# A change to a kernel

A Trainium2 kernel in raw Bass. Each change is traced through the code before it is run; then its result is given, and at the end why.

## The inputs

From the reference program:

~~~python
D_MODEL = 1024
BATCH = 1
SEQ = 128
DEPTH = 2
DEC_BATCH = 1
DEC_SEQ = 512
PAST_LEN = 128
GRID_W = 64
N_MIXERS = 2
N_DA = (DEPTH + 1) // 2
N_ML = DEPTH // 2
DA_HEADS = 8
DA_DK = 64
DA_DV = 2 * DA_DK
DA_QK = DA_HEADS * 2 * DA_DK
DA_V = DA_HEADS * DA_DV
ML_HEADS = 4
ML_DK = D_MODEL // 2 // ML_HEADS
ML_DV = D_MODEL // ML_HEADS
ML_QK = ML_HEADS * ML_DK
ML_V = ML_HEADS * ML_DV
ML_GATES = 2 * 2 * ML_HEADS
ML_IN = 2 * ML_QK + 2 * ML_V + ML_GATES
ML_CHUNK = 64
CONV_W = 3
D_FF = 2816
Q_BLOCK = 128
ROPE_THETA = 10000.0
ALPHA = (2 * DEPTH) ** 0.25
BETA = (8 * DEPTH) ** -0.25
EPS = 1e-5
kernel_name = 'hybrid_diffattn_mlstm_dit_step'
~~~

The reference program's inputs, by name, type and shape:

~~~text
x_prompt: float32 [1, 128, 1024]
x_sample: float32 [1, 512, 1024]
c: float32 [1, 1024]
cache_k: float32 [1, 1, 128, 8, 2, 64]
cache_v: float32 [1, 1, 128, 8, 128]
state_C: float32 [1, 1, 2, 4, 128, 256]
state_n: float32 [1, 1, 2, 4, 128]
state_m: float32 [1, 1, 2, 4]
c_ctx: float32 [1024]
ada_w: float32 [2, 1024, 6144]
ada_b: float32 [2, 6144]
ln_g: float32 [2, 2, 1024]
ln_b: float32 [2, 2, 1024]
da_w_qkv: float32 [1, 1024, 3072]
da_lam: float32 [1, 4, 64]
da_subln: float32 [1, 128]
da_w_o: float32 [1, 1024, 1024]
ml_w_in: float32 [1, 1024, 3088]
ml_conv_w: float32 [1, 3, 1024]
ml_conv_b: float32 [1, 1024]
ml_b_gate: float32 [1, 16]
ml_norm_w: float32 [1, 4, 256]
ml_w_out: float32 [1, 1024, 1024]
ffn_w_up: float32 [2, 1024, 5632]
ffn_conv_w: float32 [2, 3, 5632]
ffn_conv_b: float32 [2, 5632]
ffn_w_down: float32 [2, 2816, 1024]
~~~

## The kernel

This version passes the check below. Parts that the changes do not touch are left out, as marked.

~~~python
import math
from contextlib import ExitStack
import numpy as np
import concourse.bass as bass
from concourse import mybir
F32 = mybir.dt.float32
F32R = mybir.dt.float32r
ALU = mybir.AluOpType
ACT = mybir.ActivationFunctionType
AX = mybir.AxisListType
P = 128
D = 1024
KT = D // P
CTX, LAT = 128, 512
PAST = 128
C0, L0 = 0, CTX
TP = CTX + LAT
HALF = TP // 2
DFF = 2816
GH = DFF // P // 2
WMAX = GH * P
DA_HEADS, DK = 8, 64
ML_HEADS, MDK, MDV = 4, 128, 256
# ... lines 24 to 28 left out
QSCALE = DK ** -0.5
KSCALE = MDK ** -0.5
# ... lines 31 to 39 left out
PAD = 30
# ... lines 41 to 48 left out
V_MNW = V_SUB + 1
V_N0 = V_MNW + KT
V_M0 = V_N0 + 2 * ML_HEADS
V_BG = V_M0 + 2 * ML_HEADS
V_LAM = V_BG + 16
V_COND = V_LAM + 4 * DK
NV = V_COND + 2 * KT
# ... lines 56 to 65 left out
CUT = 6
# ... lines 67 to 76 left out
def _turn_uses():
    order = []
    for h in range(DA_HEADS):
# ... lines 80 to 86 left out
        if h:
            order.append(("r", h - 1))
    order += [("t", 5 * DA_HEADS - 1), ("r", DA_HEADS - 1)]
# ... lines 90 to 95 stand in the diff
    if what == "k":
# ... lines 97 to 100 left out
GR = 36
G_MAX, G_E0, G_MIN, G_WS = 0, 5, 10, 15
ABS_ROWS, A_ROWS, MAX_ROWS = 1, 2, 3
def _ml_uses():
    order = [("a", 0), ("a", 1), ("g", 0)]
    for h in range(ML_HEADS):
        if h:
            order.append(("t", 5 * h - 1))
        order += [("k", h), ("t", 5 * h)]
        if h:
            order.append(("c", h - 1))
        order.append(("t", 5 * h + 1))
        if h:
            order.append(("s", h - 1))
        order += [("n", h), ("t", 5 * h + 2), ("t", 5 * h + 3)]
    order += [("t", 5 * ML_HEADS - 1), ("c", ML_HEADS - 1), ("s", ML_HEADS - 1)]
    return {u: n for n, u in enumerate(order)}
MUSE = _ml_uses()
def _ml_unit(what, h):
# ... lines 120 to 128 left out
def hybrid_step(nc, a, o):
    ctx = ExitStack()
    with ctx:
        def sb(name, shape, dt=F32, scope=ctx):
            return scope.enter_context(nc.sbuf_tensor(name, shape, dt))
        def ps(name, shape, scope=ctx):
            return scope.enter_context(nc.psum_tensor(name, shape, F32))
        def sem(name):
            return ctx.enter_context(nc.semaphore(name))
        X = sb("X", [P, KT, TP])
# ... lines 139 to 143 left out
        vec = sb("vec", [P, NV])
        ident = sb("ident", [P, P])
        ones = sb("ones", [P, P])
        mean_w = sb("mean_w", [P, P])
        cond = sb("cond", [P, KT, 2])
# ... lines 149 to 161 left out
        h32 = [h32t[:, k, :] for k in range(2)]
# ... lines 163 to 186 left out
        with ExitStack() as s:
            O32 = sb("O32", [P, KT, TP], F32, s)
            v32 = sb("v32", [P, TP], F32, s)
            KW = TP + PAST
            KW = TP + PAST
# ... lines 192 to 213 left out
            lam = sb("lam", [P, 8], F32, s)
            lamp = sb("lamp", [P, 2, DK], F32, s)
        with ExitStack() as s:
# ... lines 217 to 242 stand in the diff
            mdn = sb("mdn", [P, 12], F32, s)
            Ar = sb("Ar", [P, TP], F32, s)
            hO = sb("hO", [P, 2, TP], F32, s)
            sig = sb("sig", [P, 2, TP], F32, s)
# ... lines 247 to 253 stand in the diff
            def decay(d, c0, c1):
                return spread[:, d, d * P + c0:d * P + c1]
# ... lines 256 to 276 left out
        with ExitStack() as s:
            mS = ps("mS", [P, 2, 512], s)
            mT = ps("mT", [P, 2, 512], s)
# ... lines 280 to 295 left out
        fw_used, frow_copied, frow_turned = sem("fw_used"), sem("frow_copied"), sem("frow_turned")
        mods_ready = sem("mods_ready")
        lw_landed = [sem(f"lw_landed{k}") for k in range(5)]
        lw_used, lrow_copied, lrow_turned, lmods_ready = (
            sem(n) for n in ("lw_used", "lrow_copied", "lrow_turned", "lmods_ready"))
        mur_ready, side_ready = sem("mur_ready"), sem("side_ready")
# ... lines 302 to 308 stand in the diff
            sem(n) for n in ("mu_done", "musq_ready", "sq_ready", "ss_ready", "va_done", "var_ready", "rstd_ready",
                             "rstd_psum", "xn_ready"))
        half_done, half_added, sx_half, ss_half, hh_hi, hh_lo = (
            sem(n) for n in ("half_done", "half_added", "sx_half", "ss_half", "hh_hi", "hh_lo"))
# ... lines 313 to 319 stand in the diff
        roped, qk_hi, qk_ready, v_hi = (sem(n) for n in ("roped", "qk_hi", "qk_ready", "v_hi"))
        kv_out = [sem("k_out"), sem("v_out")]
        ck_split, sc_part = sem("ck_split"), sem("sc_part")
# ... lines 323 to 335 stand in the diff
            return slice(c * HALF, (c + 1) * HALF)
# ... lines 337 to 481 left out
        def _(pool):
# ... lines 483 to 508 left out
            def out_split(base, n, width, first):
                for i in range(first, KT):
                    k = i % 2
                    c0 = CUT * P if i == first == 2 else 0
# ... lines 513 to 615 left out
        def _(pe):
            mm = nc.tensor.matmul
# ... lines 618 to 744 left out
            def ffn(layer, base, n):
                for half in range(2):
# ... lines 747 to 787 left out
                    else:
# ... lines 789 to 795 stand in the diff
            kept = condp[:, :, :].rearrange("p a b -> p (a b)")
            for _ in range(WARM):
                mm(pspare[:, 0, 0:KT * (PAD + 32)], ones[:, :], kept, start=True, stop=True)
            def qkv(v, ks):
                tile(v // 2, v % 2, ks)
            def scores(h, st):
# ... lines 802 to 806 left out
                if i == 4:
                    pe.wait_ge(qk_ready, 2 * h + 2)
                    spans = [(0, C0, C0 + CTX, 0), (640, C0, C0 + CTX, 1)]
                    q0 = C0
                else:
                    spans = [(512, L0 + 512, KW, 0), (0, L0, L0 + 512, 0), (1024, L0 + 384, KW, 1), (640, L0, L0 + 384, 1)]
# ... lines 813 to 997 left out
            flatT = mT[:, :, :].rearrange("p a b -> p (a b)")
            flatO = mO[:, :, :].rearrange("p a b -> p (a b)")
            def m_wait(use):
                if MUSE[use] > 0:
                    pe.wait_ge(mt_free, MUSE[use])
# ... lines 1003 to 1018 left out
            def gate_tables():
# ... lines 1020 to 1026 left out
                nc.tensor.transpose(flatT[:, 64 * G_WS:64 * G_WS + GR], gr[1][:, C0:C0 + CTX], ident[0:GR, 0:GR]).then_inc(mt_full, 1)
            def m_scores(h, st):
                i = QT[st]
                if st == 0:
                    pe.wait_ge(mk_ready, h + 1)
# ... lines 1032 to 1038 stand in the diff
                last.then_inc(ms_done, 1)
# ... lines 1040 to 1046 stand in the diff
                pe.wait_ge(pj_copied, MCOP + _ml_unit(f"v{w}", h) + 1)
                if w:
                    pe.wait_ge(mv_lo, 2 * h + 1)
                elif h > 0:
                    pe.wait_ge(mo_free, 3 * h)
                v = (h32 if h else hOt)[w]
                for c in range(5):
                    col = L0 + c * P if c < 4 else C0
# ... lines 1055 to 1068 stand in the diff
                    dv = slice(w * P, (w + 1) * P)
# ... lines 1070 to 1077 stand in the diff
                                      stop=(c == len(terms) - 1 and n == 2))
                last.then_inc(mo_full, 1)
            def m_states(h):
                pe.wait_ge(mt_free, MUSE["k", h] + 1)
                m_wait(("n", h))
# ... lines 1083 to 1099 left out
            def m_head(h):
# ... lines 1101 to 1146 left out
                early(1, range(0, 3))
# ... lines 1148 to 1153 stand in the diff
                    m_scores(h, 3)
# ... lines 1155 to 1171 left out
                else:
# ... lines 1173 to 1179 left out
                    m_turn(h, 3)
# ... lines 1181 to 1187 stand in the diff
                    last.then_inc(g_done, 1)
# ... lines 1189 to 1196 left out
        def _(act):
            fn = nc.scalar.activation
# ... lines 1199 to 1303 left out
            def ffn(layer, base):
                for half in range(2):
# ... lines 1306 to 1350 left out
                        acc_tiles(b, 2 * layer + 1, WMAX)
# ... lines 1352 to 1358 stand in the diff
                    last = fn(Hh[:, j, t0:t1], X[:, j, t0:t1], ACT.Identity, scale=la[:, j, m:m + 1], bias=lb[:, j, m:m + 1])
# ... lines 1360 to 1370 left out
            def exps(h, st):
# ... lines 1372 to 1374 left out
                for m in range(2):
                    last = fn(pr[idx % 2][:, m, 0:w], psS[:, 640 * m:640 * m + w], ACT.Exp, bias=sm[:, 2 + m:3 + m],
                              scale=QSCALE, accum_out=sm[:, 4 + m:5 + m])
# ... lines 1378 to 1464 left out
            def last_head(h):
# ... lines 1466 to 1483 left out
                turned(h, 3)
# ... lines 1485 to 1492 stand in the diff
            act.wait_ge(w_hi, 3)
# ... lines 1494 to 1507 left out
            acc_tiles(U_WO, 0, D, parted=True)
# ... lines 1509 to 1518 stand in the diff
            evac(U_MLIN // 2, 0, sx[:, :])
            act.wait_ge(g_done, 1)
            fn(gr[0], mT[0:GR, :, 0:HALF], ACT.Identity, bias=gbias[0:GR, :])
            fn(gr[1], mT[64:64 + GR, :, 0:HALF], ACT.Identity, bias=gbias[64:64 + GR, :]).then_inc(g_copied, 1)
            flat = mT[:, :, :].rearrange("p a b -> p (a b)")
# ... lines 1524 to 1530 left out
            def m_exps(h, st):
                n, i = 5 * h + st, QT[st]
                if n > 0:
                    act.wait_ge(ma_ready, n)
                if st == 0:
                    act.wait_ge(gq_ready, 1)
                    if h:
                        act.wait_ge(masked, 2 * h)
                    else:
# ... lines 1540 to 1550 stand in the diff
                act.wait_ge(mt_full, MUSE["a", 2 * h + d] + 1)
                nc.scalar.copy(decay(d, 0, 3 * P), flat[:, d * P:d * P + 3 * P]).then_inc(ab_ready, 1)
# ... lines 1553 to 1559 left out
            def m_rows_out():
                act.wait_ge(gate_steps, A_ROWS)
                for d in range(2):
                    act.dma_start(decay_rows[ML_HEADS * d:ML_HEADS * (d + 1), :], Ar[32 * d:32 * d + ML_HEADS, :]).then_inc(spread_in, 16)
            def m_turned(h, st):
                i = QT[st]
                act.wait_ge(mt_full, MUSE["t", 5 * h + st] + 1)
                if i == 4:
# ... lines 1568 to 1574 stand in the diff
                    act.wait_ge(mout_done, h)
                at, w = (C0, P) if part == 0 else (L0 + (part - 1) * 2 * P, 2 * P)
                nc.scalar.copy(hO[:, :, at:at + w], mO[:, :, 0:w]).then_inc(mo_free, 1)
            def m_silu(h, w):
                act.wait_ge(mconv, 2 * h + w + 1)
                fn(h32[w][:, :], h32[w][:, :], ACT.Silu).then_inc(msilu, 1)
            def m_q_hi(h):
                if h > 0:
                    act.wait_ge(ms_done, 5 * h)
                act.wait_ge(msilu, 2 * h + 1)
                nc.scalar.copy(mQh[:, :], h32[0][:, :]).then_inc(mq_hi, 1)
            def m_k_hi(h):
# ... lines 1587 to 1593 stand in the diff
                nc.scalar.copy(vc[:, w * P:(w + 1) * P], t[:, 4, :])
                nc.scalar.copy(mVh[:, :, w * P:(w + 1) * P], t).then_inc(mv_hi, 1)
            def m_load_c(h):
# ... lines 1597 to 1606 stand in the diff
                for d in range(2):
                    act.dma_start(o["state_C"][4 * d + h], cst[:, d, :]).then_inc(c_out, 16)
            def m_squares(h):
                act.wait_ge(mt_free, MUSE["c", h] + 1)
                fn(ss[:, :], hO[:, 0, :], ACT.Square)
                fn(rs[:, :, :].rearrange("p a b -> p (a b)"), hO[:, 1, :], ACT.Square).then_inc(msq_ready, 1)
# ... lines 1613 to 1626 left out
            def m_head(h):
                prev, last = h > 0, h + 1 == ML_HEADS
                def early(w):
                    if last:
                        mevac(f"o{w}", h, h32[w][:, :])
                    else:
                        act.wait_ge(mconv, 2 * h + 2 + w)
# ... lines 1634 to 1644 stand in the diff
                    m_turned(h, 0)
# ... lines 1646 to 1652 left out
                    m_rstd(h - 1)
# ... lines 1654 to 1659 stand in the diff
                    m_c_hi(h)
                    m_exps(h, 2)
                    early(0)
# ... lines 1663 to 1668 stand in the diff
                    early(1)
                    output_hi(O32m, mout_done, range(0, 4), per=2)
# ... lines 1671 to 1680 left out
                else:
# ... lines 1682 to 1691 left out
                        mevac("o0", h, sig[:, 0, :])
# ... lines 1693 to 1705 stand in the diff
            act.wait_ge(mconv, 1)
            evac(U_MLIN // 2, 1, sx[:, :], pairs=2)
            act.wait_ge(gate_steps, ABS_ROWS)
            fn(gr[2], gr[2], ACT.Exp, scale=-1.0)
            act.drain()
            fn(gr[2], gr[2], ACT.Ln, bias=1.0).then_inc(ln_ready, 1)
# ... lines 1712 to 1720 left out
            gate_exps()
# ... lines 1722 to 1727 stand in the diff
                act.wait_ge(mlast_done, w + 1)
                nc.scalar.copy(Hh[:, KT - 2 + w, :], O32m[:, KT - 2 + w, :]).then_inc(h_hi, 1)
            act.wait_ge(c_out, 32 * ML_HEADS)
# ... lines 1731 to 1735 left out
        def _(dve):
            tt, ts, stt = nc.vector.tensor_tensor, nc.vector.tensor_scalar, nc.vector.scalar_tensor_tensor
# ... lines 1738 to 1765 left out
            def copy_last():
                dve.wait_ge(lw_used, 4 * (NB - NP))
                nc.vector.tensor_copy(v32[:, L0:L0 + LAT], lrow).then_inc(lrow_copied, 1)
            def copy_block(half):
                dve.wait_ge(fw_used, 4 * RUN * (half + 1))
                nc.vector.tensor_copy(frow[:, :], pfrow[:, :]).then_inc(frow_copied, 1)
# ... lines 1772 to 1779 stand in the diff
                for m in range(2):
                    ts(la[:, :, m], b_scale, 1.0, None, ALU.add)
# ... lines 1782 to 1843 left out
            def layer_norm(n, base, gate, third=None):
# ... lines 1845 to 1879 left out
                def scale(j, i):
# ... lines 1881 to 2015 left out
# ... lines 2016 to 2024 stand in the diff
                dve.wait_ge(sc_done, 5 * h + st + 1)
                w = CTX if st == 0 else LAT + PAST
# ... lines 2027 to 2029 left out
                ts(sm[:, 2:4], sm[:, 0:2], -QSCALE, None, ALU.mult).then_inc(nmax_ready, 1)
# ... lines 2031 to 2156 left out
            def gate_columns():
# ... lines 2158 to 2161 left out
                for r, c in GCOL:
                    stt(out=gtmp[r:r + 4, :], in0=vec[r:r + 4, V_BG + c:V_BG + c + 4], scalar=1.0, in1=ident[r:r + 4, r:r + 4],
                        op0=ALU.mult, op1=ALU.mult, accum_out=gbias[r:r + 4, :])
                dve.drain()
# ... lines 2166 to 2182 stand in the diff
            dve.wait_ge(tri_in, 16)
            ts(mKh[:, TP:TP + P], ident[:, :], 1.0, None, ALU.mult)
            ts(mKl[:, TP:TP + P], ident[:, :], 0.0, None, ALU.mult)
            flat = mT[:, :, :].rearrange("p a b -> p (a b)")
            scan = nc.vector.tensor_tensor_scan
            lat, ctx_ = slice(L0, L0 + LAT), slice(C0, C0 + CTX)
            lat_rev, ctx_rev = slice(L0 + LAT - 1, L0 - 1, -1), slice(C0 + CTX - 1, None, -1)
            back = slice(32, GR)
            def gate_rows():
# ... lines 2192 to 2203 left out
                for span, rev in ((lat, lat_rev), (ctx_, ctx_rev)):
                    scan(O32m[back, 2, rev], ones[back, 0:1].to_broadcast([4, span.stop - span.start]), O32m[back, 0, rev], 0.0,
                         ALU.mult, ALU.add)
                dve.drain()
# ... lines 2208 to 2220 stand in the diff
                    last = tt(mst[r, :], O32m[r, 3, c:c + 1], O32m[r, 2, c:c + 1], ALU.add)
                last.then_inc(gate_steps, 1)
                dve.drain()
            def gate_tables():
                dve.wait_ge(mt_full, MUSE["g", 0] + 1)
# ... lines 2226 to 2230 left out
            def m_mask(h, d):
# ... lines 2232 to 2234 left out
                else:
                    dve.wait_ge(ab_ready, d + 1)
                t = (spread[:, d, :] if h else flat[:, 0:5 * P]).rearrange("p (i k) -> p i k", i=5)
                tt(am[:, d, :].rearrange("p (i k) -> p i k", i=5), t, trm[:, d, None, :].to_broadcast([P, 5, P]),
                   ALU.add).then_inc(masked if h else mt_free, 1)
            def m_combine(h, st):
# ... lines 2241 to 2254 stand in the diff
                    dve.drain()
                stt(out=mdn[:, 4:6], in0=mdn[:, 0:2], scalar=-1.0, in1=mdn[:, 0:2], op0=ALU.mult, op1=ALU.max)
# ... lines 2257 to 2261 left out
                if n > 0:
                    p = MUSE["t", n - 1]
                    dve.wait_ge(mt_full, p + 1)
                if i < 4:
# ... lines 2266 to 2275 stand in the diff
                    op1=ALU.add).then_inc(ma_ready, 1)
            def m_turned(h, st):
                i = QT[st]
                dve.wait_ge(mat_hi, 5 * h + st + 1)
                if i == 4:
# ... lines 2281 to 2287 stand in the diff
                if h > 1:
                    dve.wait_ge(mv_full, 2 * (h - 1) + w + 1)
                elif h == 1 and w == 1:
                    dve.wait_ge(mt_full, MUSE["k", 0] + 1)
                c = h32[w]
                tap = [col(V_MCW + KT * t + 4 * w + h) for t in range(3)]
                conv(c, sx, tap, col(V_MCB + 4 * w + h)).then_inc(mconv, 1)
            def m_q_lo(h):
                dve.wait_ge(mq_hi, 2 * h + 1)
                tt(mQl[:, :], h32[0][:, :], mQh[:, :].bitcast(F32), ALU.subtract)
# ... lines 2298 to 2304 stand in the diff
                t = mO[:, :, :].rearrange("p a b -> p (a b)")[:, 0:5 * P].rearrange("p (c q) -> p c q", c=5)
# ... lines 2306 to 2317 stand in the diff
                    x = hO[:, w, :].rearrange("p (a b) -> p a b", a=2)
                    last = stt(out=x, in0=mT[:, :, 0:HALF], scalar=-1.0 / MDV, in1=x, op0=ALU.mult, op1=ALU.add)
                last.then_inc(mt_free, 1)
            def last_centre(h):
                dve.wait_ge(mt_full, MUSE["c", h] + 1)
# ... lines 2323 to 2336 left out
            def m_final(h):
# ... lines 2338 to 2345 left out
                last.then_inc(mout_done, 1)
            def m_head(h):
                prev, last = h > 0, h + 1 == ML_HEADS
# ... lines 2349 to 2354 stand in the diff
                    m_c_lo(h)
# ... lines 2356 to 2358 left out
                    m_centre(h - 1)
# ... lines 2360 to 2365 stand in the diff
                    m_v_lo(h, 1)
                    m_turned(h, 0)
                    m_combine(h, 1)
                    m_c_lo(h)
                m_turned(h, 1)
# ... lines 2371 to 2378 stand in the diff
                    m_conv(h + 1, 1)
# ... lines 2380 to 2388 left out
            m_mask(0, 0)
# ... lines 2390 to 2395 stand in the diff
            last_centre(ML_HEADS - 1)
# ... lines 2397 to 2428 left out
def _layout(x):
# ... lines 2430 to 2434 left out
    order = [[t for j in range(h * GH, (h + 1) * GH) for t in (j, 2 * GH + j)] for h in range(2)]
# ... lines 2436 to 2438 left out
    vec = [cols(x["ada_b"])] + [cols(x["ln_g"]), cols(x["ln_b"])]
# ... lines 2440 to 2482 left out
~~~

## The check

Each version is built for the chip and then run in the instruction-level simulator with its race detector on. The run must end, and the outputs must be finite and agree with the reference within bounds. A version can fail by a data race, a semaphore race, a deadlock, NaN or inf, wrong values, a read of memory that it has not written, or a refusal by the build. The simulator fills memory that was never written with NaN and refuses most reads of bytes that still belong to an earlier tile.

## Change 1, to the kernel above

~~~diff
--- before.py
+++ after.py
@@ -90,6 +90,8 @@
     return {u: n for n, u in enumerate(order)}
 USE = _turn_uses()
 QT = (4, 0, 1, 2, 3)
+HL = LAT // 2
+NC = TP + P
 def _qkv_unit(what, h):
     if what == "q":
         return 3 * h - 1 if h else 0
@@ -217,26 +219,32 @@
             O32m = sb("O32m", [P, KT, TP], F32, s)
             mQh = sb("mQh", [P, TP], F32R, s)
             mQl = sb("mQl", [P, TP], F32R, s)
-            mKh = sb("mKh", [P, TP + P + 2], F32R, s)
-            mKl = sb("mKl", [P, TP + P + 2], F32R, s)
+            mKh = sb("mKh", [P, NC + 4], F32R, s)
+            mKl = sb("mKl", [P, NC + 4], F32R, s)
             mVh = sb("mVh", [P, 5, MDV], F32R, s)
             mVl = sb("mVl", [P, 5, MDV], F32R, s)
-            mCh = sb("mCh", [P, 2, MDV], F32R, s)
-            mCl = sb("mCl", [P, 2, MDV], F32R, s)
-            mAh = sb("mAh", [P, 6, 2 * P], F32R, s)
-            mAl = sb("mAl", [P, 6, 2 * P], F32R, s)
+            mCh = sb("mCh", [P, 4, MDV], F32R, s)
+            mCl = sb("mCl", [P, 4, MDV], F32R, s)
+            mAh = sb("mAh", [P, 4, 2 * P], F32R, s)
+            mAl = sb("mAl", [P, 4, 2 * P], F32R, s)
             mAph = sb("mAph", [P, P], F32R, s)
             mApl = sb("mApl", [P, P], F32R, s)
             with ExitStack() as g:
                 wgf = sb("wgf", [P, KT, 16], F32, g)
                 wgh = sb("wgh", [P, KT, GROWS], F32R, g)
                 wgl = sb("wgl", [P, KT, GROWS], F32R, g)
-            mW = sb("mW", [P, 2, LAT], F32, s)
-            mA = sb("mA", [P, 6 * P], F32, s)
+            mW = sb("mW", [P, 2, HL], F32, s)
+            mA = sb("mA", [P, 4 * P], F32, s)
             vc = sb("vc", [P, MDV + 2], F32, s)
             kw = sb("kw", [P, 2, P], F32, s)
             c0 = sb("c0", [P, 2, MDV], F32, s)
-            cst = c0
+            with ExitStack() as g:
+                kws = sb("kws", [P, 2, HL], F32, g)
+                cst = sb("cst", [P, 2, MDV], F32, g)
+            kTh = sb("kTh", [P, 4, P], F32R, s)
+            kTl = sb("kTl", [P, 4, P], F32R, s)
+            mref = sb("mref", [P, 8], F32, s)
+            nsum = sb("nsum", [P, 4], F32, s)
             spread = sb("spread", [P, 2, 5 * P], F32, s)
             am = sb("am", [P, 2, 5 * P], F32, s)
             gq = sb("gq", [P, 16, 2, ML_HEADS], F32, s)
@@ -247,7 +255,7 @@
             trm = sb("trm", [P, 2, P], F32, s)
             gnb = sb("gnb", [P, 1], F32, s)
             gbias = sb("gbias", [P, 1], F32, s)
-            gm0 = sb("gm0", [P, 1], F32, s)
+            gm0 = sb("gm0", [P, 3], F32, s)
             gtmp = sb("gtmp", [P, 4], F32, s)
             hOt = [hO[:, k, :] for k in range(2)]
             gr = [O32m[0:GR, k, :] for k in range(6)]
@@ -302,7 +310,7 @@
         coef_ready, x_scaled = sem("coef_ready"), sem("x_scaled")
         aw_used = sem("aw_used")
         row_copied, row_turned = sem("row_copied"), sem("row_turned")
-        cond_ready, cond_padded, ones_ready = sem("cond_ready"), sem("cond_padded"), sem("ones_ready")
+        cond_steps, ones_ready = sem("cond_steps"), sem("ones_ready")
         h_hi, h_ready = sem("h_hi"), sem("h_ready")
         o_ready, x_ready = sem("o_ready"), sem("x_ready")
         mu_done, musq_ready, sq_ready, ss_ready, va_done, var_ready, rstd_ready, rstd_psum, xn_ready = (
@@ -313,7 +321,7 @@
         conv_ready, silu_ready, prod_ready, g_hi, g_ready = (
             sem(n) for n in ("conv_ready", "silu_ready", "prod_ready", "g_hi", "g_ready"))
         out_done, y_ready = sem("out_done"), sem("y_ready")
-        lam_prod, lam_exp = sem("lam_prod"), sem("lam_exp")
+        lam_steps = sem("lam_steps")
         sc_done, nmax_ready, exp_ready, att_ready = (sem(n) for n in ("sc_done", "nmax_ready", "exp_ready", "att_ready"))
         t_full, t_free = sem("t_full"), sem("t_free")
         at_hi = sem("at_hi")
@@ -323,13 +331,13 @@
         ckc_hi = sem("ckc_hi")
         o_full, o_free, osq_ready, onorm, rms_ready = (
             sem(n) for n in ("o_full", "o_free", "osq_ready", "onorm", "rms_ready"))
-        (wg_in, wg_clear, tri_in, wgh_ready, wg_ready, g_done, g_copied, gate_steps, ln_ready, gx_ready,
+        (wg_in, wg_steps, tri_in, g_done, g_copied, gate_steps, ln_ready, gx_ready,
          gq_ready, ab_ready, mt_full, mt_free, ms_done, ma_ready, mk_ready, me_ready, mat_hi, mo_full, mo_free,
-         msq_ready, mrstd, mconv, msilu, mq_hi, mc_hi, c0_in, c0_split, mv_full, mv_hi, mv_lo, c_out, mout_done, sig_ready) = (
+         msq_ready, mrstd, mconv, msilu, mq_hi, mc_hi, c0_in, state_steps, state_casts, state_keys, state_sums, mv_full, mv_hi, mv_lo, c_out, mout_done, sig_ready) = (
             sem(n) for n in (
-                "wg_in", "wg_clear", "tri_in", "wgh_ready", "wg_ready", "g_done", "g_copied", "gate_steps", "ln_ready", "gx_ready", "gq_ready", "ab_ready", "mt_full", "mt_free", "ms_done", "ma_ready", "mk_ready",
+                "wg_in", "wg_steps", "tri_in", "g_done", "g_copied", "gate_steps", "ln_ready", "gx_ready", "gq_ready", "ab_ready", "mt_full", "mt_free", "ms_done", "ma_ready", "mk_ready",
                 "me_ready", "mat_hi", "mo_full", "mo_free", "msq_ready", "mrstd", "mconv", "msilu", "mq_hi",
-                "mc_hi", "c0_in", "c0_split", "mv_full", "mv_hi", "mv_lo", "c_out", "mout_done", "sig_ready"))
+                "mc_hi", "c0_in", "state_steps", "state_casts", "state_keys", "state_sums", "mv_full", "mv_hi", "mv_lo", "c_out", "mout_done", "sig_ready"))
         decay_rows = nc.dram_tensor("decay_rows", [2 * ML_HEADS, TP], F32).ap()
         block = ctx.enter_context(nc.Block())
         def cols_of(c):
@@ -789,7 +797,7 @@
                         with pe.Fori(1, KT // 2) as i:
                             down(i)
             pe.wait_ge(ones_ready, 1)
-            pe.wait_ge(cond_padded, 1)
+            pe.wait_ge(cond_steps, 2)
             ada_block(0)
             ada_block(1)
             ada_turn(0)
@@ -1032,7 +1040,10 @@
                 if h + st > 0:
                     pe.wait_ge(ma_ready, 5 * h + st)
                 q0 = C0 if i == 4 else L0 + i * P
-                spans = [(C0, C0 + CTX)] if i == 4 else [(L0, L0 + LAT), (L0 + LAT, L0 + LAT + P + 2)]
+                if st == 1:
+                    pe.wait_ge(state_keys, 3 * h + 2)
+                k_first = L0 + HL * (i // 2)
+                spans = [(C0, C0 + CTX)] if i == 4 else [(k_first, k_first + HL), (TP, NC + 4)]
                 for bank, (k0, k1) in enumerate(spans):
                     for n, (q, kk) in enumerate(((mQh, mKh), (mQh, mKl), (mQl, mKh))):
                         last = mm(mS[:, bank, 0:k1 - k0], q[:, q0:q0 + P], kk[:, k0:k1], start=(n == 0), stop=(n == 2))
@@ -1040,7 +1051,7 @@
             def m_turn(h, st):
                 pe.wait_ge(ma_ready, 5 * h + st + 1)
                 m_wait(("t", 5 * h + st))
-                for c in range(1 if st == 0 else 6):
+                for c in range(1 if st == 0 else 4):
                     last = nc.tensor.transpose(flatT[:, c * P:(c + 1) * P], mA[:, c * P:(c + 1) * P], ident[:, :])
                 last.then_inc(mt_full, 1)
             def m_turn_v(h, w):
@@ -1055,14 +1066,26 @@
                     last = nc.tensor.transpose(flatO[:, c * P:(c + 1) * P], v[:, col:col + P], ident[:, :])
                 last.then_inc(mv_full, 1)
             def m_turn_k(h):
+                pe.wait_ge(state_keys, 3 * h + 1)
                 m_wait(("k", h))
-                nc.tensor.transpose(flatT[:, 0:P], h32[1][:, C0:C0 + CTX], ident[:, :]).then_inc(mt_full, 1)
+                for c in range(4):
+                    nc.tensor.transpose(flatT[:, c * P:(c + 1) * P], kws[:, c // 2, (c % 2) * P:(c % 2 + 1) * P], ident[:, :])
+                nc.tensor.transpose(flatT[:, 4 * P:5 * P], h32[1][:, C0:C0 + CTX], ident[:, :]).then_inc(mt_full, 1)
+            def m_update(h):
+                pe.wait_ge(mt_free, MUSE["k", h] + 1)
+                pe.wait_ge(mv_lo, 2 * h + 2)
+                for d in range(2):
+                    for n, (k_, v_) in enumerate((k_, v_) for c in (2 * d, 2 * d + 1)
+                                                 for k_, v_ in ((kTh[:, c, :], mVh[:, c, :]), (kTh[:, c, :], mVl[:, c, :]),
+                                                                (kTl[:, c, :], mVh[:, c, :]))):
+                        last = mm(mS[:, d, HL:2 * HL], k_, v_, start=(n == 0), stop=(n == 5))
+                last.then_inc(state_sums, 1)
             def m_values(h, part):
                 pe.wait_ge(mt_free, MUSE["t", 5 * h + 2 * part] + 1)
                 if part == 0:
                     pe.wait_ge(mv_lo, 2 * h + 2)
                 if part == 1:
-                    pe.wait_ge(c0_split, h + 1)
+                    pe.wait_ge(state_keys, 3 * h + 3)
                 if h + part > 0:
                     pe.wait_ge(mo_free, 3 * h + part)
                 for w in range(2):
@@ -1070,8 +1093,10 @@
                     if part == 0:
                         terms = [(mVh[:, 4, dv], mVl[:, 4, dv], mAph[:, :], mApl[:, :])]
                     else:
-                        terms = [(mVh[:, c, dv], mVl[:, c, dv], mAh[:, c, :], mAl[:, c, :]) for c in range(4)]
-                        terms += [(mCh[:, d, dv], mCl[:, d, dv], mAh[:, 4 + d, :], mAl[:, 4 + d, :]) for d in range(2)]
+                        keys = ((0, 0), (1, 1)) if part == 1 else ((2, 0), (3, 1))
+                        terms = [(mVh[:, c, dv], mVl[:, c, dv], mAh[:, t, :], mAl[:, t, :]) for c, t in keys]
+                        states = ((0, 2), (3, 3)) if part == 1 else ((2, 2), (1, 3))
+                        terms += [(mCh[:, c, dv], mCl[:, c, dv], mAh[:, t, :], mAl[:, t, :]) for c, t in states]
                     for c, (vh, vl, th, tl) in enumerate(terms):
                         for n, (v_, t_) in enumerate(((vh, th), (vh, tl), (vl, th))):
                             last = mm(mO[:, w, 0:P if part == 0 else 2 * P], v_, t_, start=(c == 0 and n == 0),
@@ -1148,6 +1173,7 @@
                 if prev:
                     m_square_sum(h - 1)
                 m_values(h, 0)
+                m_update(h)
                 early(1, range(3, 5))
                 m_states(h)
                 if last:
@@ -1181,7 +1207,7 @@
                     unit("o1", h, FULL if h else range(4, 8))
             def gate_half(i, c):
                 if i == 0:
-                    pe.wait_ge(wg_ready, 1)
+                    pe.wait_ge(wg_steps, 3)
                 for j in FULL:
                     last = gates(j, (0, 1, 2), c)
                 if i:
@@ -1352,7 +1378,7 @@
                     else:
                         out_tiles(b, WMAX)
             act.wait_ge(vec_in, 16)
-            fn(cond[:, :, :].rearrange("p a b -> p (a b)"), vec[:, V_COND:V_COND + 2 * KT], ACT.Silu).then_inc(cond_ready, 1)
+            fn(cond[:, :, :].rearrange("p a b -> p (a b)"), vec[:, V_COND:V_COND + 2 * KT], ACT.Silu).then_inc(cond_steps, 1)
             def build(j):
                 act.wait_ge(xin[j], 16)
                 for t0, t1, m in SPANS:
@@ -1485,8 +1511,8 @@
                 exps(h, 4)
                 rms(h - 1)
             nc.scalar.preload_act_table_set("natural_log_exp_and_others")
-            act.wait_ge(lam_prod, 1)
-            fn(lam[:, 2:4], lam[:, 0:2], ACT.Exp).then_inc(lam_exp, 1)
+            act.wait_ge(lam_steps, 1)
+            fn(lam[:, 2:4], lam[:, 0:2], ACT.Exp).then_inc(lam_steps, 1)
             load_cache(0)
             copy_q(0)
             copy_kv(0, 0, h32[1])
@@ -1509,10 +1535,10 @@
             norm(0, h_tile, spare=U_FFN0)
             ffn(0, U_FFN0)
             act.wait_ge(wg_in, 16)
-            act.wait_ge(wg_clear, 1)
+            act.wait_ge(wg_steps, 1)
             for r, c in GCOL:
                 last = nc.scalar.copy(wgh[:, :, r:r + 4], wgf[:, :, c:c + 4])
-            last.then_inc(wgh_ready, 1)
+            last.then_inc(wg_steps, 1)
             norm(1, h_tile, spare=U_MLIN)
             act.wait_ge(w_hi, U_MLIN + 3 - 2 * away[0])
             split(U_MLIN // 2 + 1, 1, free=U_MLIN)
@@ -1540,11 +1566,11 @@
                         act.wait_ge(mt_free, MUSE["a", 1] + 1)
                 for d in range(2):
                     bias = gq[:, G_MAX + i, d, h:h + 1]
-                    at = 0 if i == 4 else i * P
-                    if i < 4 and d == 0 and i > 0:
-                        fn(mW[:, 0, 0:i * P], decay(0, 0, i * P), ACT.Exp, bias=bias)
-                    if i < 4 and d == 1 and i < 3:
-                        fn(mW[:, 1, (i + 1) * P:LAT], decay(1, i * P, 3 * P), ACT.Exp, bias=bias)
+                    at = 0 if i == 4 else i % 2 * P
+                    if i < 4 and d == 0 and i % 2:
+                        fn(mW[:, 0, 0:P], decay(0, (i - 1) * P, i * P), ACT.Exp, bias=bias)
+                    if i < 4 and d == 1 and i % 2 == 0:
+                        fn(mW[:, 1, P:2 * P], decay(1, i * P, (i + 1) * P), ACT.Exp, bias=bias)
                     last = fn(mW[:, d, at:at + P], am[:, d, i * P:(i + 1) * P], ACT.Exp, bias=bias)
                 last.then_inc(me_ready, 1)
             def m_ab(h, d):
@@ -1568,7 +1594,7 @@
                     nc.scalar.copy(mAph[:, :], flat[:, 0:P]).then_inc(mat_hi, 1)
                 else:
                     c = (i % 2) * P
-                    nc.scalar.copy(mAh[:, :, c:c + P], flat[:, 0:6 * P].rearrange("p (c q) -> p c q", c=6)).then_inc(mat_hi, 1)
+                    nc.scalar.copy(mAh[:, :, c:c + P], flat[:, 0:4 * P].rearrange("p (c q) -> p c q", c=4)).then_inc(mat_hi, 1)
             def m_out(h, part):
                 act.wait_ge(mo_full, 3 * h + part + 1)
                 if part == 0 and h > 0:
@@ -1587,7 +1613,7 @@
                 n0 = vec[:, V_N0:V_N0 + 2 * ML_HEADS].rearrange("p (d h) -> p d h", d=2)[:, :, h]
                 act.wait_ge(msilu, 2 * h + 2)
                 nc.scalar.copy(mKh[:, 0:TP], h32[1][:, :])
-                nc.scalar.copy(mKh[:, TP + P:TP + P + 2], n0).then_inc(mq_hi, 1)
+                nc.scalar.copy(mKh[:, NC:NC + 4:3], n0).then_inc(mq_hi, 1)
             def m_v_hi(h, w):
                 act.wait_ge(mv_full, 2 * h + w + 1)
                 t = mO[:, :, :].rearrange("p a b -> p (a b)")[:, 0:5 * P].rearrange("p (c q) -> p c q", c=5)
@@ -1597,10 +1623,22 @@
                 act.dma_start(c0[:, :, :], a["state_C"][:, h]).then_inc(c0_in, 16)
             def m_c_hi(h):
                 act.wait_ge(c0_in, 16 * (h + 1))
-                nc.scalar.copy(mCh[:, :, :], c0[:, :, :]).then_inc(mc_hi, 1)
+                nc.scalar.copy(mCh[:, 0:2, :], c0[:, :, :]).then_inc(mc_hi, 1)
+            def m_state_weights(h):
+                act.wait_ge(state_steps, 2 * h + 1)
+                for d in range(2):
+                    fn(kws[:, d, :], spread[:, d, d * HL:(d + 1) * HL], ACT.Exp, bias=mref[:, 2 + d:3 + d])
+                fn(mref[:, 6:8], mref[:, 4:6], ACT.Exp).then_inc(state_casts, 1)
+            def m_keys_hi(h):
+                act.wait_ge(mt_full, MUSE["k", h] + 1)
+                nc.scalar.copy(kTh[:, :, :], flat[:, 0:4 * P].rearrange("p (c k) -> p c k", c=4)).then_inc(state_casts, 1)
+            def m_state_hi(h):
+                act.wait_ge(state_steps, 2 * h + 2)
+                nc.scalar.copy(mCh[:, 2:4, :], c0[:, :, :]).then_inc(state_casts, 1)
             def m_states(h):
                 act.wait_ge(mt_full, MUSE["n", h] + 1)
-                act.wait_ge(c0_split, h + 1)
+                if h:
+                    act.wait_ge(c_out, 32 * h)
                 nc.scalar.copy(nst[:, :, h:h + 1], mT[:, :, MDV:MDV + 1])
                 nc.scalar.copy(cst[:, :, :], mT[:, :, 0:MDV]).then_inc(mt_free, 1)
                 act.drain()
@@ -1634,11 +1672,12 @@
                         mevac("qk"[w], h + 1, sx[:, :])
                 if prev:
                     act.wait_ge(mk_ready, h + 1)
+                    m_state_weights(h)
                     mevac("v0", h, h32[0][:, :], src=mO)
                     m_exps(h, 0)
                     m_turned(h - 1, 4)
                     m_exps(h, 1)
-                    act.wait_ge(mt_full, MUSE["k", h] + 1)
+                    m_keys_hi(h)
                     mevac("v1", h, h32[1][:, :])
                     m_out(h - 1, 2)
                     m_c_hi(h)
@@ -1654,6 +1693,7 @@
                 else:
                     m_v_hi(h, 0)
                     m_exps(h, 0)
+                    m_keys_hi(h)
                     m_v_hi(h, 1)
                     m_exps(h, 1)
                     m_turned(h, 0)
@@ -1663,6 +1703,7 @@
                     m_turned(h, 1)
                 m_exps(h, 3)
                 m_states(h)
+                m_state_hi(h)
                 if last:
                     m_out(h, 0)
                     m_turned(h, 2)
@@ -1693,13 +1734,14 @@
                     m_q_hi(h + 1)
                     m_turned(h, 3)
                     m_k_hi(h + 1)
-                    act.wait_ge(c_out, 32 * (h + 1))
+                    act.wait_ge(state_keys, 3 * h + 3)
                     m_load_c(h + 1)
                     mevac("o1", h, sig[:, 1, :])
             def gate_exps():
                 act.wait_ge(gate_steps, MAX_ROWS)
-                m0 = gm0[0:GR, :]
-                fn(gr[4][:, L0:TP], gr[3][:, L0:TP], ACT.Exp, scale=-1.0, bias=m0)
+                for i in range(2):
+                    t = slice(L0 + HL * i, L0 + HL * (i + 1))
+                    fn(gr[4][:, t], gr[3][:, t], ACT.Exp, scale=-1.0, bias=gm0[0:GR, 1 + i:2 + i])
                 fn(gr[4][:, 0:L0], gr[3][:, 0:L0], ACT.Exp, scale=-1.0)
                 fn(gr[5], gr[5], ACT.Exp, scale=-1.0)
                 fn(gr[1][:, C0:C0 + CTX], Ar[0:GR, C0:C0 + CTX], ACT.Exp, bias=gnb[0:GR, :]).then_inc(gx_ready, 1)
@@ -1722,6 +1764,7 @@
             m_ab(0, 1)
             m_rows_out()
             mevac("o0", 0, sig[:, 0, :])
+            m_state_weights(0)
             for h in range(ML_HEADS):
                 m_head(h)
             for w in range(2):
@@ -1772,8 +1815,8 @@
             def pad_cond(t):
                 nc.vector.memset(t[:, :, :], 0.0)
                 dve.drain()
-                dve.wait_ge(cond_ready, 1)
-                nc.vector.tensor_copy(t[:, :, PAD:PAD + 2], cond[:, :, :]).then_inc(cond_padded, 1)
+                dve.wait_ge(cond_steps, 1)
+                nc.vector.tensor_copy(t[:, :, PAD:PAD + 2], cond[:, :, :]).then_inc(cond_steps, 1)
             def first_bias():
                 dve.wait_ge(vec_in, 16)
                 b_shift, b_scale = (vec[:, V_ADAB + w * KT:V_ADAB + (w + 1) * KT] for w in range(2))
@@ -2016,9 +2059,9 @@
             lv = vec[:, V_LAM:V_LAM + 4 * DK].rearrange("p (a b) -> p a b", a=4)
             tt(lamp[:, :, :], lv[:, 0:4:2, :], lv[:, 1:4:2, :], ALU.mult)
             dve.drain()
-            nc.vector.tensor_reduce(lam[:, 0:2], lamp[:, :, :], AX.X, ALU.add).then_inc(lam_prod, 1)
+            nc.vector.tensor_reduce(lam[:, 0:2], lamp[:, :, :], AX.X, ALU.add).then_inc(lam_steps, 1)
             ts(lam[:, 6:7], vec[:, V_SUB:V_SUB + 1], 1.0 - LAM_INIT, None, ALU.mult)
-            dve.wait_ge(lam_exp, 1)
+            dve.wait_ge(lam_steps, 2)
             stt(out=lam[:, 4:5], in0=lam[:, 3:4], scalar=-LAM_INIT, in1=lam[:, 2:3], op0=ALU.add, op1=ALU.subtract)
             dve.drain()
             def nmax(h, st):
@@ -2166,17 +2209,19 @@
                 for d in range(2):
                     r, c = 32 * d, V_M0 + ML_HEADS * d
                     stt(out=gtmp[r:r + 4, :], in0=vec[r:r + 4, c:c + 4], scalar=1.0, in1=ident[r:r + 4, r:r + 4],
-                        op0=ALU.mult, op1=ALU.mult, accum_out=gm0[r:r + 4, :])
+                        op0=ALU.mult, op1=ALU.mult, accum_out=gm0[r:r + 4, 0:1])
+                dve.drain()
+                ts(gm0[:, 1:3], gm0[:, 0:1].to_broadcast([P, 2]), 1.0, None, ALU.mult)
                 dve.drain()
             dve.wait_ge(wg_in, 16)
             nc.vector.memset(wgl[:, :, :].bitcast(F32), 0.0)
             dve.drain()
-            ts(wgh[:, :, :], wgl[:, :, :].bitcast(F32), 0.0, None, ALU.mult).then_inc(wg_clear, 1)
+            ts(wgh[:, :, :], wgl[:, :, :].bitcast(F32), 0.0, None, ALU.mult).then_inc(wg_steps, 1)
             gate_columns()
-            dve.wait_ge(wgh_ready, 1)
+            dve.wait_ge(wg_steps, 2)
             for r, c in GCOL:
                 last = tt(wgl[:, :, r:r + 4], wgf[:, :, c:c + 4], wgh[:, :, r:r + 4].bitcast(F32), ALU.subtract)
-            last.then_inc(wg_ready, 1)
+            last.then_inc(wg_steps, 1)
             layer_norm(1, U_MLIN - KT, 5 * KT, third=U_MLIN + 2)
             nc.vector.memset(vc[:, MDV:MDV + 2], 1.0)
             nc.vector.memset(gnb[:, :], 0.0)
@@ -2208,13 +2253,16 @@
                 tt(Ar[0:GR, :], gr[1], b, ALU.subtract).then_inc(gate_steps, 1)
                 dve.drain()
                 mx = gr[3]
-                scan(mx[:, lat], Ar[0:GR, lat], Ar[0:GR, lat], gm0[0:GR, :], ALU.max, ALU.max)
+                scan(mx[:, lat], Ar[0:GR, lat], Ar[0:GR, lat], gm0[0:GR, 0:1], ALU.max, ALU.max)
                 scan(mx[:, ctx_], Ar[0:GR, ctx_], Ar[0:GR, ctx_], 0.0, ALU.max, ALU.max)
                 dve.drain()
-                scan(O32m[back, 3, lat_rev], Ar[back, lat_rev], Ar[back, lat_rev], gm0[back, :], ALU.max, ALU.max)
+                scan(O32m[back, 3, lat_rev], Ar[back, lat_rev], Ar[back, lat_rev], gm0[back, 0:1], ALU.max, ALU.max)
                 scan(O32m[back, 3, ctx_rev], Ar[back, ctx_rev], Ar[back, ctx_rev], 0.0, ALU.max, ALU.max)
                 dve.drain()
                 tt(gr[5], mx, b, ALU.add)
+                for d, c in ((0, L0 + HL - 1), (1, L0 + HL)):
+                    r = slice(32 * d, 32 * d + 4)
+                    nc.vector.tensor_copy(gm0[r, 2 - d:3 - d], O32m[r, 3, c:c + 1])
                 for d, c in ((0, C0 + CTX - 1), (1, C0)):
                     r = slice(32 * d, 32 * d + 4)
                     ts(gnb[r, :], O32m[r, 3, c:c + 1], -1.0, math.log(KSCALE), ALU.mult, ALU.add)
@@ -2241,14 +2289,15 @@
                 n, i = 5 * h + st, QT[st]
                 dve.wait_ge(me_ready, n + 1)
                 dve.wait_ge(ms_done, n + 1)
-                w = [(0, P), (0, P)] if i == 4 else [(0, (i + 1) * P), (i * P, LAT)]
+                w = [(0, P), (0, P)] if i == 4 else [(0, (i % 2 + 1) * P), (i % 2 * P, HL)]
                 for d in range(2):
                     a_, b_ = w[d]
                     stt(out=mW[:, d, a_:b_], in0=mS[:, 0, a_:b_], scalar=KSCALE, in1=mW[:, d, a_:b_], op0=ALU.mult, op1=ALU.mult,
                         accum_out=mdn[:, d:d + 1])
                 e0 = gq[:, G_E0 + i, :, h]
                 if i < 4:
-                    tt(mdn[:, 2:4], e0, mS[:, 1, P:P + 2], ALU.mult)
+                    n_first = P + 2 * (i // 2)
+                    tt(mdn[:, 2:4], e0, mS[:, 1, n_first:n_first + 2], ALU.mult)
                 dve.drain()
                 if i < 4:
                     tt(mdn[:, 0:2], mdn[:, 0:2], mdn[:, 2:4], ALU.add)
@@ -2266,10 +2315,10 @@
                     tt(mdn[:, 8:10], mdn[:, 6:8], e0, ALU.mult)
                     dve.drain()
                     for d in range(2):
-                        ts(mA[:, (4 + d) * P:(5 + d) * P], mS[:, 1, 0:P], mdn[:, 8 + d:9 + d], None, ALU.mult)
-                    if i < 3:
-                        ts(mA[:, (i + 1) * P:LAT], mW[:, 1, (i + 1) * P:LAT], mdn[:, 7:8], None, ALU.mult)
-                d0 = 0 if i == 4 else i * P
+                        ts(mA[:, (2 + d) * P:(3 + d) * P], mS[:, 1, 0:P], mdn[:, 8 + d:9 + d], None, ALU.mult)
+                    if i % 2 == 0:
+                        ts(mA[:, P:HL], mW[:, 1, P:HL], mdn[:, 7:8], None, ALU.mult)
+                d0 = 0 if i == 4 else i % 2 * P
                 ts(mA[:, 0:d0 + P], mW[:, 0, 0:d0 + P], mdn[:, 6:7], None, ALU.mult)
                 dve.drain()
                 stt(out=mA[:, d0:d0 + P], in0=mW[:, 1, d0:d0 + P], scalar=mdn[:, 7:8], in1=mA[:, d0:d0 + P], op0=ALU.mult,
@@ -2281,7 +2330,7 @@
                     tt(mApl[:, :], flat[:, 0:P], mAph[:, :].bitcast(F32), ALU.subtract).then_inc(mt_free, 1)
                 else:
                     c = (i % 2) * P
-                    tt(mAl[:, :, c:c + P], flat[:, 0:6 * P].rearrange("p (c q) -> p c q", c=6),
+                    tt(mAl[:, :, c:c + P], flat[:, 0:4 * P].rearrange("p (c q) -> p c q", c=4),
                        mAh[:, :, c:c + P].bitcast(F32), ALU.subtract).then_inc(mt_free, 1)
             def m_conv(h, w):
                 dve.wait_ge(pj_copied, MCOP + _ml_unit("qk"[w], h) + 1)
@@ -2298,7 +2347,7 @@
             def m_k_lo(h):
                 n0 = vec[:, V_N0:V_N0 + 2 * ML_HEADS].rearrange("p (d h) -> p d h", d=2)[:, :, h]
                 dve.wait_ge(mq_hi, 2 * h + 2)
-                tt(mKl[:, TP + P:TP + P + 2], n0, mKh[:, TP + P:TP + P + 2].bitcast(F32), ALU.subtract)
+                tt(mKl[:, NC:NC + 4:3], n0, mKh[:, NC:NC + 4:3].bitcast(F32), ALU.subtract)
                 tt(mKl[:, 0:TP], h32[1][:, :], mKh[:, 0:TP].bitcast(F32), ALU.subtract).then_inc(mk_ready, 1)
             def m_v_lo(h, w):
                 dve.wait_ge(mv_hi, 2 * h + w + 1)
@@ -2306,12 +2355,53 @@
                 tt(mVl[:, :, w * P:(w + 1) * P], t, mVh[:, :, w * P:(w + 1) * P].bitcast(F32), ALU.subtract).then_inc(mv_lo, 1)
             def m_c_lo(h):
                 dve.wait_ge(mc_hi, h + 1)
-                tt(mCl[:, :, :], c0[:, :, :], mCh[:, :, :].bitcast(F32), ALU.subtract).then_inc(c0_split, 1)
+                tt(mCl[:, 0:2, :], c0[:, :, :], mCh[:, 0:2, :].bitcast(F32), ALU.subtract)
+            def m_state_max(h):
+                m0 = vec[:, V_M0:V_M0 + 2 * ML_HEADS].rearrange("p (d h) -> p d h", d=2)[:, :, h]
+                for d in range(2):
+                    nc.vector.tensor_reduce(mref[:, d:d + 1], spread[:, d, d * HL:(d + 1) * HL], AX.X, ALU.max)
+                dve.drain()
+                tt(mref[:, 0:2], mref[:, 0:2], m0, ALU.max)
+                dve.drain()
+                ts(mref[:, 2:4], mref[:, 0:2], -1.0, None, ALU.mult)
+                tt(mref[:, 4:6], m0, mref[:, 0:2], ALU.subtract).then_inc(state_steps, 1)
+            def m_keys(h):
+                n0 = vec[:, V_N0:V_N0 + 2 * ML_HEADS].rearrange("p (d h) -> p d h", d=2)[:, :, h]
+                dve.wait_ge(state_casts, 3 * h + 1)
+                for d in range(2):
+                    t = L0 + HL * d
+                    last = stt(out=kws[:, d, :], in0=h32[1][:, t:t + HL], scalar=KSCALE, in1=kws[:, d, :], op0=ALU.mult,
+                               op1=ALU.mult, accum_out=nsum[:, d:d + 1])
+                last.then_inc(state_keys, 1)
+                tt(nsum[:, 2:4], n0, mref[:, 6:8], ALU.mult)
+                dve.drain()
+                tt(nsum[:, 2:4], nsum[:, 2:4], nsum[:, 0:2], ALU.add)
+                dve.drain()
+                for d in range(2):
+                    ts(mKh[:, NC + 2 - d:NC + 3 - d], nsum[:, 2 + d:3 + d], 1.0, None, ALU.mult)
+                dve.drain()
+                for d in range(2):
+                    c = slice(NC + 2 - d, NC + 3 - d)
+                    last = tt(mKl[:, c], nsum[:, 2 + d:3 + d], mKh[:, c].bitcast(F32), ALU.subtract)
+                last.then_inc(state_keys, 1)
+            def m_state_sum(h):
+                dve.wait_ge(state_sums, h + 1)
+                for d in range(2):
+                    last = stt(out=c0[:, d, :], in0=c0[:, d, :], scalar=mref[:, 6 + d:7 + d], in1=mS[:, d, HL:2 * HL],
+                               op0=ALU.mult, op1=ALU.add)
+                last.then_inc(state_steps, 1)
+            def m_state_lo(h):
+                dve.wait_ge(state_casts, 3 * h + 3)
+                tt(mCl[:, 2:4, :], c0[:, :, :], mCh[:, 2:4, :].bitcast(F32), ALU.subtract).then_inc(state_keys, 1)
             def m_weights(h):
                 dve.wait_ge(mt_full, MUSE["k", h] + 1)
                 for d in range(2):
-                    last = ts(kw[:, d, :], flat[:, 0:P], gq[:, G_WS, d, h:h + 1], None, ALU.mult)
-                last.then_inc(mt_free, 1)
+                    ts(kw[:, d, :], flat[:, 4 * P:5 * P], gq[:, G_WS, d, h:h + 1], None, ALU.mult)
+                dve.wait_ge(state_casts, 3 * h + 2)
+                if h:
+                    dve.wait_ge(c_out, 32 * h)
+                tt(kTl[:, :, :], flat[:, 0:4 * P].rearrange("p (c k) -> p c k", c=4), kTh[:, :, :].bitcast(F32),
+                   ALU.subtract).then_inc(mt_free, 1)
             def m_centre(h):
                 dve.wait_ge(mt_full, MUSE["c", h] + 1)
                 for w in range(2):
@@ -2349,6 +2439,8 @@
                 if prev:
                     m_mask(h, 0)
                     m_mask(h, 1)
+                    m_state_max(h)
+                    m_keys(h)
                     m_turned(h - 1, 4)
                     m_combine(h, 0)
                     m_weights(h)
@@ -2360,6 +2452,7 @@
                     m_v_lo(h, 1)
                 else:
                     gate_tables()
+                    m_keys(h)
                     m_v_lo(h, 0)
                     m_combine(h, 0)
                     m_weights(h)
@@ -2371,8 +2464,10 @@
                 m_combine(h, 2)
                 if not last:
                     m_conv(h + 1, 0)
+                m_state_sum(h)
                 if prev:
                     m_final(h - 1)
+                m_state_lo(h)
                 m_turned(h, 2)
                 m_combine(h, 3)
                 if not last:
@@ -2390,6 +2485,7 @@
             m_q_lo(0)
             m_k_lo(0)
             m_mask(0, 1)
+            m_state_max(0)
             for h in range(ML_HEADS):
                 m_head(h)
             m_turned(ML_HEADS - 1, 4)
~~~

### Trace

1. Hunks, in order.
 - HL = 256 and NC = 768 added.
 - mKh/mKl end at NC + 4; mCh/mCl grow to 4 blocks, mAh/mAl shrink to 4; mW and mA shrink; cst leaves c0; kws and cst sit in a nested scope g, followed by kTh, kTl, mref, nsum.
 - gm0 has 3 columns.
 - cond_steps, lam_steps and wg_steps merge semaphores; state_steps, state_casts, state_keys and state_sums are new.
 - PE: m_scores spans 256 keys plus columns TP to NC + 4; m_turn does 4 blocks; m_turn_k does 5; m_update writes mS[:, d, 256:512]; m_values uses new terms.
 - ACT: m_exps halved; m_state_weights, m_keys_hi, m_state_hi added; the c_out wait moves; gate_exps uses two biases.
 - DVE: gm0 columns, m_combine indices, m_state_max, m_keys, m_state_sum, m_state_lo, m_weights, and their places in m_head.

2. Merged semaphores. cond_steps: ACT brings it to 1, `dve.wait_ge(cond_steps, 1)` precedes the DVE increment, PE waits 2. lam_steps: DVE 1, ACT waits 1 and makes 2, DVE waits 2. wg_steps: DVE 1, ACT 2, DVE 3, PE waits 3. Each increment follows a wait on the one before, so no wait can be met by another increment.

3. New semaphores. state_steps comes only from DVE: m_state_max(h) gives 2h+1, m_state_sum(h) gives 2h+2. state_casts comes only from ACT: 3h+1, 3h+2, 3h+3 by weights, keys, state. state_keys comes only from DVE: m_keys twice, then m_state_lo. For h = 0 these run 1, 2, 3; for h = 3 they run 10, 11, 12. The counts agree with every wait.

4. Does c0 survive its rescaling in place? m_c_lo waits mc_hi, after ACT read c0. m_state_sum then writes c0, incrementing state_steps; ACT's m_state_hi reads it; m_state_lo waits state_casts 3h+3. The next load waits `state_keys, 3 * h + 3`. That line closes it.

5. Scope g with kws and cst. It closes before kTh, so kTh (4*128*4 = 2048 B) takes kws's bytes (2*256*4 = 2048 B) and kTl takes cst's. kTh is written after `mt_full, MUSE["k", h] + 1`, when PE has read kws. kTl is written after `c_out, 32 * h`, and ACT rewrites cst after `mt_full, MUSE["n", h] + 1`. PE issues m_update(h), which reads kTl, ahead of m_states(h), and MATMULs complete in program order. The next m_state_weights(h+1) writes kws over kTh only after `mk_ready, h + 2` and state_steps 2h+3, both later on DVE than m_state_sum(h), which waited for state_sums. The alias is guarded.

6. The older scope holding wgf, wgh and wgl. The same closing lets mW, mA and whatever follows overlay those three. Sizes per partition: wgf 8*16*4 = 512 B. GROWS is not printed, but r indexes wgh columns as well as gate rows, and `mT[64:64 + GR, ...]` is read, so GROWS is at least 100; at 100 each of wgh and wgl is 3200 B. wgl then lies at 3712 to 6912.
 Before: mW 4096 + mA 3072 = 7168, so vc began past wgl.
 Now: mW 2048 + mA 2048 = 4096, so vc covers 4096 to 5128, and `vc[:, MDV:MDV + 2]` is bytes 5120 to 5128, inside wgl. That is element 352, block j = 3, columns 52 and 53. c0 begins near 6152, also inside wgl.

7. What orders that vc write against the gate matmuls? DVE runs `layer_norm(1, ...)` and then `nc.vector.memset(vc[:, MDV:MDV + 2], 1.0)` with no wait between. PE's gate_half waits wg_steps 3 and reads the gate weights against normalised columns that this layer norm supplies; its completion is g_done, which only ACT is shown waiting on. DVE's later gate steps come after the memset. The layer_norm and gates bodies are left out, so a hidden wait cannot be excluded, but the printed lines hold no edge from gate reads to the memset. Columns 52 and 53 appear to be zero padding, so values might survive; the unordered access remains.

8. PSUM banks of mS. Each mS bank is 512 fp32, one 2 KiB bank. m_update writes columns 256 to 511 of banks 0 and 1; m_scores writes lower columns of the same banks. Does `start=True` in a later m_scores spoil the sums? It clears has_written bits over the bank, not data (the Trainium skill, PSUM — Partial Sum Buffer), and the sum group is already finished. Values survive.

9. Bank access in time. The last head on DVE, h = 3: m_combine(3, 2) ends with `.then_inc(ma_ready, 1)`, making 18. `if not last` skips the conv, so the next instructions are m_state_sum(3): after state_sums 4 they read `mS[:, d, HL:2 * HL]` for d = 0 and 1.
 On PE: m_update(3), early, m_states(3), `if last:` then `m_scores(h, 3)` directly. Its one relevant wait is `pe.wait_ge(ma_ready, 5 * h + st)` = 18; the state_keys wait is only for st == 1. It then writes mS bank 0, columns 0 to 255, and bank 1, columns 0 to 131.
 So ma_ready 18 releases PE to write both banks while DVE starts reading both. Neither side waits for the other: m_scores does not wait state_steps, and m_state_sum waits only state_sums.

10. Do disjoint columns excuse it? No. The skill's PSUM page says a TensorE write and a VectorE read on one bank and quadrant collide even at disjoint columns, and asks for semaphores by bank. All 128 partitions are used, so every quadrant matches.

11. Could m_values(h, 1) order it through `state_keys, 3 * h + 3`? In the last head m_scores(3, 3) follows m_states(3) directly, and m_values(3, 1) comes after it on PE. The edge comes too late. m_update itself is also exposed: its waits, mt_free for "k" and mv_lo, do not say that DVE has finished reading mS in m_combine(h, 2). The exact neighbours there are left out.

12. Remaining places. The strides `NC:NC + 4:3` name 768 and 771; m_keys fills 769 and 770 before state_keys 3h+2, which PE awaits at st == 1. At st = 0 only context columns are read. m_combine's n_first is P or P + 2, matching the 132 columns. Forward and backward pairing in m_values is consistent: keys 0, 1 with states 0 and 3, then keys 2, 3 with states 2 and 1. m_keys awaits state_casts 3h+1, which ACT gives before the head; no cycle appears.

13. Weighing. The handshakes count correctly and the arithmetic looks sound. Two unordered accesses stand: the vc memset into bytes of wgl, met earlier, and the DVE read of mS in m_state_sum against m_scores(3, 3), where both sides are released by the same increment. The first leans on unprinted bodies; the second is on printed lines. Both are of one kind, so the forecast is a data race, PSUM bank conflict included.

Verdict before the run: it fails with a data race (chance of passing: 9 in 100).

### Result

The version failed with a data race.

~~~text
RaceCondition: Single-core race (core 0)
WRITE(vc) without proper synchronization with prior op READ(wgl) which is PE instruction #5810, but this WRITE is only synchronized with PE instructions through #5773.
Prior Instruction I-7605 :  PE Matmult out=[dt.float32@mT_set+512:[[1024, 100], [1, 320]]] in=[dt.float32r@Hh_set+2240:[[5120, 128], [1, 320]], dt.float32r@wgl_set+300:[[800, 128], [1, 100]]] start_tensor_calc=False stop_tensor_calc=False tile_size=(128, 128) tile_position=(0, 0) 
Current Instruction I-15323 : DVE Memset out=[dt.float32@vc_set+256:[[258, 128], [1, 2]]] mode=Const constant=1065353216 
  F
~~~

## Trying a fix

Step 7 found it: DVE memset I-15323 writes `vc` over `wgl`, which PE matmult I-7605 (#5810) reads; DVE is synchronised with PE only through #5773. Steps 9 and 11 name the same missing order on `mS`. The memset needs an edge after the gates; `mS` needs bank waits.

~~~diff
--- before.py
+++ after.py
@@ -1043,4 +1043,6 @@
                 if st == 1:
                     pe.wait_ge(state_keys, 3 * h + 2)
+                if st == 3:
+                    pe.wait_ge(state_steps, 2 * h + 2)
                 k_first = L0 + HL * (i // 2)
                 spans = [(C0, C0 + CTX)] if i == 4 else [(k_first, k_first + HL), (TP, NC + 4)]
@@ -1073,4 +1075,5 @@
                 nc.tensor.transpose(flatT[:, 4 * P:5 * P], h32[1][:, C0:C0 + CTX], ident[:, :]).then_inc(mt_full, 1)
             def m_update(h):
+                pe.wait_ge(ma_ready, 5 * h + 3)
                 pe.wait_ge(mt_free, MUSE["k", h] + 1)
                 pe.wait_ge(mv_lo, 2 * h + 2)
@@ -2224,5 +2227,4 @@
             last.then_inc(wg_steps, 1)
             layer_norm(1, U_MLIN - KT, 5 * KT, third=U_MLIN + 2)
-            nc.vector.memset(vc[:, MDV:MDV + 2], 1.0)
             nc.vector.memset(gnb[:, :], 0.0)
             dve.wait_ge(tri_in, 16)
@@ -2272,4 +2274,5 @@
             def gate_tables():
                 dve.wait_ge(mt_full, MUSE["g", 0] + 1)
+                nc.vector.memset(vc[:, MDV:MDV + 2], 1.0)
                 t = flat.rearrange("p (s d c) -> p s d c", s=16, d=2)
                 nc.vector.tensor_copy(gq[:, :, :, :], t[:, :, :, 0:ML_HEADS]).then_inc(mt_free, 1)
~~~

The memset now follows PE's gate-table transpose, hence the gate matmuls, and precedes the `mt_free` increment for "k" that `m_states` awaits. `ma_ready` 5h + 3 ends DVE's `mS` reads before `m_update`; `state_steps` 2h + 2 ends `m_state_sum` before `m_scores(h, 3)`. No space changes. The new risk is a deadlock: between the two, `m_conv(h + 1, 0)` likely needs only earlier PE work, but the left-out order decides. Passing is likelier than not. Chance of passing: 77 in 100.

The patched version passed the check.

The run confirms the cure: the memset of `vc` now follows PE's gate-table transposes, and PE runs those after the gate matmuls. Neither the move of the memset nor the two `mS` waits were tested alone. The first wait keeps `m_update(h)` from running beside `m_combine(h, 2)`, and the second keeps `m_scores(h, 3)` from running beside `m_state_sum(h)`; each pair touches the same banks of `mS`. The forecast guessed at left-out lines for `m_conv(h + 1, 0)`; the pass shows no deadlock. `c0` still overlays `wgl`, and the call of its first load is unprinted, so its order rests on left-out lines; the passing run reported no race there. The patched version was not run on a chip.

## Why change 1 failed

The deciding rule is the checker's: a write must be ordered after another engine's earlier read of the same bytes, as the message states. Before the change the same memset needed no wait: `mW` and `mA` took 4096 + 3072 = 7168 bytes, so `vc` lay past the end of `wgl` at 6912.

For this pair, likely only the checker objects: elements 352 and 353 are columns 52 and 53, so they feed output rows 52 and 53 of `mT`, while the printed evacuations read `mT[0:GR` and `mT[64:64 + GR`, rows 0 to 35 and 64 to 99. No run on a chip shows it.

The trace in hindsight. Steps 6 and 7 decided it; the message settles 100 columns and the absence of a hidden wait, on both of which those steps leaned without the bodies.

Step 12 is false in "before the head": for h > 0, `m_state_weights(h)` runs inside ACT's `m_head`, ahead of `m_exps(h, 0)`. Step 13 is false in "both sides are released by the same increment": DVE issues that increment, and its `mS` read waits on `state_sums`.

Step 11 leaves the neighbours of `m_update` open. The second fault, `mS` shared by `m_state_sum(3)` and `m_scores(3, 3)`, was reported by no run; the patched version orders it with the wait on `state_steps`.

To carry over. When a change resizes or reorders buffers allocated after a closed scope, recompute in bytes which later buffers now overlay the freed ones, and find what orders the old reads and writes before each such buffer's first write, constant memsets included.
